# A change to a kernel

A Trainium2 kernel in raw Bass. Each change is traced through the code before it is run; then its result is given, and at the end why.

## The inputs

From the reference program:

~~~python
D_MODEL = 1024
BATCH = 1
SEQ = 256
DEPTH = 1
ATT_HEADS = 16
ATT_KV_HEADS = 2
ATT_HEAD_DIM = 64
WINDOW = 128
ROPE_DIM = ATT_HEAD_DIM // 4
ROPE_THETA = 500000.0
ML_HEADS = 8
ML_QK_DIM = 64
ML_V_DIM = 128
ML_CHUNK = 64
GATE_CAP = 15.0
PEER_HEADS = 8
PEER_KEY_DIM = 128
N_KEYS = 128
N_EXPERTS = N_KEYS * N_KEYS
PEER_TOPK = 16
PEER_TOKEN_BLOCK = 128
EPS = 1e-6
ATT_Q_W = ATT_HEADS * ATT_HEAD_DIM
ATT_KV_W = ATT_KV_HEADS * ATT_HEAD_DIM
ML_QK_W = ML_HEADS * ML_QK_DIM
ML_V_W = ML_HEADS * ML_V_DIM
IN_SPLITS = (ATT_Q_W, ATT_KV_W, ATT_KV_W, ML_QK_W, ML_QK_W, ML_V_W, ML_HEADS, ML_HEADS, ML_V_W, D_MODEL, D_MODEL)
IN_WIDTH = ATT_Q_W + 2 * ATT_KV_W + 2 * ML_QK_W + 2 * ML_V_W + 2 * ML_HEADS + 2 * D_MODEL
SB_HEADS = 8
SB_HEAD_DIM = 64
SB_WIDTH = SB_HEADS * SB_HEAD_DIM
Q_BLOCK = 128
HG_HEADS = 4
HG_KEY_DIM = 128
HG_VAL_DIM = 128
HG_KEY_WIDTH = HG_HEADS * HG_KEY_DIM
HG_WIDTH = HG_HEADS * HG_VAL_DIM
HG_CHUNK = 64
MIX_WIDTH = SB_WIDTH + HG_WIDTH
def setup_inputs(seed=0):
    out = dict(first_inputs(seed))
    for name, value in second_inputs(seed + 1).items():
        if name != "x":
            out[name + "_2"] = value
    return out
def setup_inputs(seed=0):
    import zlib
    import numpy as np
    out = dict(_drawn_inputs(seed))
    spreads = {}
    factors = {'ml_i_bias': 8.0,
     'q_norm_gain': 6.15,
     'k_norm_gain': 6.124,
     'attn_sinks': 28.399,
     'ml_out_norm_gain': 3.222,
     'norm1_g_2': 4.511,
     'q_norm_g_2': 25.824,
     'k_norm_g_2': 27.954,
     'lb_table_2': 3.214,
     'hg_norm_g_2': 8.0,
     'norm2_g_2': 13.508}
    for name, (base, spread) in spreads.items():
        noise = np.random.default_rng([zlib.crc32(name.encode()), seed]).standard_normal(out[name].shape)
        drawn = base * np.exp(spread * noise) if base else spread * noise
        out[name] = __import__('jax').numpy.asarray(drawn.astype(out[name].dtype))
    for name, factor in factors.items():
        out[name] = (out[name] * factor).astype(out[name].dtype)
    return out
~~~

## The kernel

This version passes the check below. Parts that the changes do not touch are left out, as marked.

~~~python
from contextlib import ExitStack
import numpy as np
import concourse.bass as bass
from concourse import mybir
F32 = mybir.dt.float32
R32 = mybir.dt.float32r
U32 = mybir.dt.uint32
I32 = mybir.dt.int32
ALU = mybir.AluOpType
ACT = mybir.ActivationFunctionType
AX = mybir.AxisListType.X
P = 128
S = 256
NB = S // P
D = 1024
KT = D // P
# ... lines 17 to 19 left out
ROPE = AD // 4
RH = ROPE // 2
ROPE_THETA = 500000.0
MH, MQ, MV = 8, 64, 128
# ... lines 24 to 33 left out
MI0 = MV0 + MH * MV
MF0 = MI0 + MH
MO0 = MF0 + MH
# ... lines 37 to 49 left out
CW = 512
# ... lines 51 to 55 left out
HALF = CW // 2
SLOTS = 2
KU = KT // 2
# ... lines 59 to 62 left out
TWO_PI_PARTS = (6.28125, 0.0019352436065673828, 6.357301884918343e-08)
MAGIC = 12582912.0
PI_IN = 3.1415925
def inv_freq():
    return (np.float32(ROPE_THETA) ** (-np.arange(0, ROPE, 2, dtype=np.float32) / np.float32(ROPE))).astype(np.float32)
def build(nc, a, out):
    ctx = ExitStack()
    with ctx:
# ... lines 71 to 73 left out
        def sem(name):
            if name not in made:
                made[name] = ctx.enter_context(nc.semaphore(name))
            return made[name]
# ... lines 78 to 81 left out
        w_hi = sb("w_hi", [P, 2, KT, HALF], R32)
        w_lo = sb("w_lo", [P, 2, KT, HALF], R32)
# ... lines 84 to 87 left out
        hT_hi = sb("hT_hi", [P, KT, S], R32)
# ... lines 89 to 91 left out
        ps = ctx.enter_context(nc.psum_tensor("ps", [P, 8, 512], F32))
        class Area:
            def __init__(self, at=0):
                self.at = at
            def take(self, *shape, dt=F32):
                n = int(np.prod(shape))
# ... lines 98 to 114 left out
        gcol = sb("gcol", [P, 4, KT])
# ... lines 116 to 118 left out
        turn = sb("turn", [P, 4, 2, NB, RH])
        sinks = sb("sinks", [P, AH])
        ifbias = sb("ifbias", [P, 2, MH])
        pos_i = sb("pos_i", [P, NB], I32)
        freq = sb("freq", [P, RH])
# ... lines 124 to 151 left out
        first_hi = Area(at_q).take(KT, HALF + 2 * MH, dt=R32)
        first_lo = Area(at_att).take(KT, HALF + 2 * MH, dt=R32)
        sq = Area(at_gates).take(NB * HALF)
        rt = Area(at_gates + 512).take(4, NB, 4, RH)
# ... lines 156 to 197 left out
        def at(first, *shape, dt=F32):
            return Area(first).take(*shape, dt=dt)
# ... lines 200 to 242 left out
        ang = sb("ang", [P, 4, NB, RH])
        cs = sb("cs", [P, 2, NB, RH])
        posf = sb("posf", [P, NB])
# ... lines 246 to 253 left out
        def pick_row(k, first, n):
            if k in ARENA_PICKS:
                return rows_a[:, ARENA_PICKS.index(k), first:first + n]
            if k == XN_ROW:
                return xn[:].rearrange("p a b -> p (a b)")[:, first:first + n]
            return rows_w[:, RING_ROWS.index(k), first:first + n]
# ... lines 260 to 264 left out
        w1 = wview(a["w_in"])
# ... lines 266 to 271 left out
        def add_columns(name, w, c0):
            add_split(name, *[w[:, :, c0 + g * HALF:c0 + (g + 1) * HALF] for g in range(2)])
        add_split("kv", w1[:, :, AK0:MQ0])
        for nm, c0, c1 in (("aq", AQ0, AK0), ("mq", MQ0, MK0), ("mk", MK0, MV0), ("mv", MV0, MI0), ("mo", MO0, GA0), ("gates", GA0, W1N)):
            for c in range(c0, c1, CW):
                add_columns(nm, w1, c)
# ... lines 278 to 294 left out
        for nm, t in (("branch_sb", 0), ("branch_hg", KU)):
            add_split(nm, *[v[:, t:t + KU, g * CW:(g + 1) * CW] for g in range(2)])
# ... lines 297 to 314 left out
        FLAT = ("down", "branch_sb", "branch_hg")
# ... lines 316 to 322 left out
                per_slot[n % SLOTS, g] = per_slot.get((n % SLOTS, g), 0) + 16
                loads[n, g] = per_slot[n % SLOTS, g]
        def slot_sem(n, g):
            return sem(f"w_loaded{n % SLOTS}{'ab'[g]}")
        def raw_half(n, g):
            half = ring[:, n % SLOTS, :, :].rearrange("p t c -> p (t c)")
            if n == 0:
                return half[:, 0:KT * (HALF + 2 * MH)].rearrange("p (t c) -> p t c", c=HALF + 2 * MH)
            half = half[:, g * KT * HALF:(g + 1) * KT * HALF]
            return half.rearrange("p (t c) -> p t c", c=HALF)
        def split_units(n, g):
            cols = HALF if chunks[n][0] in FLAT else chunks[n][1][g].shape[2] + (2 * MH if n == 0 else 0)
            return [(unit[n, g] + v, slice(v * KU, (v + 1) * KU), cols) for v in range(2)]
        def hi_of(n, u):
# ... lines 337 to 344 stand in the diff
                    act.wait_ge(slot_sem(n, g), loads[n, g])
                if n == 0 and t.start == 0:
                    act.wait_ge(sem("gate_cols"), 16)
                if u >= 4:
                    act.wait_ge(sem("unit_used"), u - 3)
                act.activation(hi_of(n, u)[:, t, 0:cols], raw_half(n, g)[:, t, 0:cols], ACT.Copy).then_inc(sem("hi_ready"), 1)
                if n == NPEER and g == 0 and first == 0:
                    break
        def lower_parts(pool, n, g):
            for u, t, cols in split_units(n, g):
                pool.wait_ge(sem("hi_ready"), u + 1)
                pool.tensor_tensor(lo_of(n, u)[:, t, 0:cols], raw_half(n, g)[:, t, 0:cols], hi_of(n, u)[:, t, 0:cols].bitcast(F32),
                                   ALU.subtract).then_inc(sem("lo_ready"), 1)
        def halves_of(first, last):
            return [(n, g) for n in range(first, last) for g in range(len(chunks[n][1]))]
# ... lines 360 to 392 left out
        def _(sp):
            for b in range(NB):
                sp.dma_start(xres[:, b, :], a["x"][b * P:(b + 1) * P, :]).then_inc(sem(f"x_loaded{b}"), 16)
            for n, (nm, views) in enumerate(chunks):
# ... lines 397 to 401 left out
                if n == NO1:
                    sp.wait_ge(sem("in_turned"), TURNED_HM + 4)
# ... lines 404 to 407 left out
                for g, v in enumerate(views):
# ... lines 409 to 412 left out
                    if nm == "down":
                        to = raw_half(n, g).rearrange("p (r t) c -> p r (t c)", r=2)
                    elif nm in FLAT:
                        to = raw_half(n, g).rearrange("p t c -> p (t c)").rearrange("p (t c) -> p t c", c=CW)
                    else:
                        to = raw_half(n, g)[:, :, 0:v.shape[2]]
                    if n in (0, NPEER) and g == 0:
                        sp.dma_start(to[:, 0:KU, :], v[:, 0:KU, :]).then_inc(sem(f"unit_loaded{n}"), 16)
                        to, v = to[:, KU:KT, :], v[:, KU:KT, :]
# ... lines 422 to 435 left out
        def _(pool):
            step = [0]
            def link(ins):
                step[0] += 1
                ins.then_inc(sem("pool_step"), 1)
                pool.wait_ge(sem("pool_step"), step[0])
# ... lines 442 to 449 left out
            pool.affine_select(out=mask_band[:, 0, :], in_=mask_band[:, 0, :], compare_op=ALU.is_gt, fill=NEG, base=0,
# ... lines 451 to 464 left out
            def masks_stick():
                pool.memset(mask_str[:], 0.0)
                link(pool.memset(tri[:], 1.0))
                pool.affine_select(out=mask_str[:], in_=mask_str[:], compare_op=ALU.is_gt, fill=NEG, base=0,
# ... lines 469 to 519 left out
        def _(pe):
            n_half = [0]
            def begin_half(evac, first, apart=0):
                h = n_half[0]
                if h - first >= LB + apart:
                    pe.wait_ge(sem(evac), h - first - LB + 1 - apart)
                elif h - first >= LB:
                    pe.wait_ge(sem("qk_left"), h - first - LB + 1)
                n_half[0] += 1
                return ps[:, (h - first + (2 if apart else 0)) % LB, :]
            def split_half(n, g, tok, bank, x_hi=hT_hi, x_lo=hT_lo, mixed=None, fresh=None):
                for u, ts, cols in split_units(n, g):
# ... lines 532 to 535 left out
                    for t in range(ts.start, ts.stop):
                        if fresh is not None:
                            pe.wait_ge(sem("in_low"), fresh + max(t + 1, 2))
                        for j in range(2):
                            js = slice(j * P, (j + 1) * P)
                            if tok:
                                to = bank[:, j * cols:(j + 1) * cols] if n else ps[:, 2 + j, 0:cols]
                                parts = ((x_hi[:, t, js], hi[:, t, 0:cols]), (x_hi[:, t, js], lo[:, t, 0:cols]), (x_lo[:, t, js], hi[:, t, 0:cols]))
# ... lines 544 to 551 left out
            for b in range(NB):
                for t in range(KT):
# ... lines 554 to 556 left out
                    if b and t % 2:
                        ins.then_inc(sem("in_turned"), 1)
# ... lines 559 to 647 left out
                    ins.then_inc(sem("ml_qk"), 1)
            def turn_hm(_):
                for t in range(KT):
                    pe.wait_ge(sem("hm_tok"), t + 1)
                    for b in range(NB):
                        ins = pe.transpose(ps[:, 4 + t // 2, (t % 2) * S + b * P:(t % 2) * S + (b + 1) * P], hs[:, b, t, :], ident[:])
                    if t % 2:
                        ins.then_inc(sem("in_turned"), 1)
            def turn_x2(i):
                pe.wait_ge(sem("x2_ready"), i + 1)
                for t in (2 * i, 2 * i + 1):
                    for b in range(NB):
                        ins = pe.transpose(ps[:, 4 + i, (t % 2) * S + b * P:(t % 2) * S + (b + 1) * P], xres[:, b, t * P:(t + 1) * P], ident[:])
                ins.then_inc(sem("in_turned"), 1)
# ... lines 662 to 667 stand in the diff
                    if k:
                        pe.wait_ge(sem("p1_evac"), N1H + k - 3 - NQK)
                    else:
                        pe.wait_ge(sem("att_split"), NATT)
                    split_half(n, g, False, ps[:, ABANK[k], :], attT_hi, attT_lo)
                for what, k in after1[i]:
                    do[what](k)
            for k, (n, g) in enumerate(halves_of(NML, NO1)):
                split_half(n, g, False, ps[:, 4 + k, :], hmT_hi, hmT_lo, fresh=None if k else LOW_HM)
            for i, (n, g) in enumerate(halves_of(NO1, NQUERY)):
                split_half(n, g, True, ps[:, ABANK[i], :], mixT_hi, mixT_lo, 0)
                if i:
                    turn_x2(i - 1)
# ... lines 681 to 692 left out
            def first_query(n, g):
                for j in range(2):
                    to = ps[:, ABANK[3 * j], 0:S]
                    js = slice(j * P, (j + 1) * P)
                    for u, ts, cols in split_units(n, g):
# ... lines 698 to 700 left out
                        for t in range(ts.start, ts.stop):
                            if j == 0:
                                pe.wait_ge(sem("in_low"), LOW_X2 + max(t + 1, 2))
                            pe.matmul(to, hi[:, t, js], hT_hi[:, t, :], start=(t == 0), stop=False, skip_group_check=True)
                            pe.matmul(to, hi[:, t, js], hT_lo[:, t, :], start=False, stop=False, skip_group_check=True)
                            ins = pe.matmul(to, lo[:, t, js], hT_hi[:, t, :], start=False, stop=(t == KT - 1), skip_group_check=True)
# ... lines 707 to 725 left out
            def turn_scaled(b):
                pe.wait_ge(sem("r3_ready"), 2 * b + 1)
                for t in range(KT):
# ... lines 729 to 731 left out
                    if t % 2:
                        ins.then_inc(sem("in_turned"), 1)
# ... lines 734 to 832 left out
            for v, (x_hi, x_lo) in enumerate(((osbT_hi, osbT_lo), (ohgT_hi, ohgT_lo))):
                if v:
                    pe.wait_ge(sem("ohg_ready"), 1)
                for g in range(2):
                    for u, _, _ in split_units(N2 + v, g):
                        pe.wait_ge(sem("lo_ready"), u + 1)
                        hi, lo = [w[:, u // 2 % 2].rearrange("p a c -> p (a c)").rearrange("p (t c) -> p t c", c=CW) for w in (w_hi, w_lo)]
                        for j in range(4):
                            to = ps[:, 4 * v + 2 * g + j // 2, (j % 2) * S:(j % 2 + 1) * S]
                            js = slice(j * P, (j + 1) * P)
                            for t in range(2 * (u % 2), 2 * (u % 2) + 2):
                                for e, (still, moving) in enumerate(((hi[:, t, js], x_hi[:, t, :]), (hi[:, t, js], x_lo[:, t, :]), (lo[:, t, js], x_hi[:, t, :]))):
                                    ins = pe.matmul(to, still, moving, start=(t == 0 and j % 2 == 0 and e == 0), stop=(t == KU - 1 and e == 2),
# ... lines 846 to 848 left out
            def turn_sum(i):
# ... lines 850 to 853 left out
                ins.then_inc(sem("in_turned"), 1)
# ... lines 855 to 859 left out
            def last_down(c):
                n, g = down_half[c]
                pe.wait_ge(sem("hid_ready"), c + 1)
                units = [u for u, _, _ in split_units(n, g)]
# ... lines 864 to 874 left out
            def down(c):
                n, g = down_half[c]
                pe.wait_ge(sem("hid_ready"), c + 1)
                for u, _, _ in split_units(n, g):
# ... lines 879 to 893 left out
                    split_half(n, g, False, ps[:, (2 * c + g) % 4, :], fresh=None if c or g else LOW_X4)
                    if c == 0 and g == 0:
                        pe.wait_ge(sem("r4_ready"), 1)
                        pe.wait_ge(sem("in_low"), LOW_X4 + 2)
                        for b in range(NB):
                            ins = pe.matmul(ps[:, 4, b * P:(b + 1) * P], ones[:], diag_r[:, b, :], start=True, stop=True)
                        ins.then_inc(sem("rbc_done"), 1)
                if c % 2 or c == NFF - 1:
                    for e in range(c - c % 2, c + 1):
                        (last_down if e == NFF - 1 else down)(e)
        @block.scalar
        def _(act):
            step = [0]
            def link(ins):
# ... lines 908 to 917 stand in the diff
                act.wait_ge(sem(f"x_loaded{b}"), 16)
# ... lines 919 to 929 stand in the diff
            seen = [chunks[n][0] for n in range(N2)]
            def leave1(n, g):
                h = unit[n, g] // 2
                nm = chunks[n][0]
                c = seen[:n].count(nm)
                act.wait_ge(sem("unit_used"), unit[n, g] + 2)
                bank = ps[:, (h + 2) % LB, :]
                col = c * CW + g * HALF
                by_block = bank.rearrange("p (b c) -> p b c", b=NB)
                if nm == "kv":
                    act.activation(p1[:, :, AV0:MQ0], ps[:, 2:4, AKV * AD:HALF], ACT.Copy)
                    act.activation(p1[:, :, MQ0:MQ0 + 2 * MH], ps[:, 2:4, HALF:HALF + 2 * MH], ACT.Copy).then_inc(sem("gates_left"), 1)
                    act.activation(sq[:, 0:NB * AKV * AD].rearrange("p (b c) -> p b c", b=NB), ps[:, 2:4, 0:AKV * AD],
# ... lines 943 to 947 left out
                if nm in ("mq", "mk"):
                    dst = mqT if nm == "mq" else mkT
                    ins = act.activation(dst[:, 2 * g:2 * g + 2, :], bank.rearrange("p (a b) -> p a b", a=2), ACT.Copy)
                elif nm == "mv":
                    ins = act.activation(mva[:, :, 4 * c + 2 * g:4 * c + 2 * g + 2, 0:MV], bank.rearrange("p (b h v) -> p b h v", b=NB, v=MV), ACT.Copy)
                elif nm == "mo":
                    ins = act.activation(mo[:, :, col:col + HALF], by_block, ACT.Copy)
# ... lines 955 to 959 left out
            def sines(_):
                act.wait_ge(sem("angles"), 1)
                act.activation(cs[:], ang[:, 2:4, :, :], ACT.Sin).then_inc(sem("sines"), 1)
                act.wait_ge(sem("gates_raw"), 1)
                act.activation(gt[:, 2:4, :, :], gt[:, 0:2, :, :], ACT.Tanh, scale=1.0 / CAP).then_inc(sem("gates_tanh"), 1)
                act.preload_act_table_set(LOG_EXP)
            def qk_root(i):
                act.wait_ge(sem("qk_ms"), i + 1)
                n = NB * (4 if i else AKV)
                link(act.activation(hst[:, 1, 0:n], hst[:, 0, 0:n], ACT.Ln, scale=1.0 / AD, bias=eps_col[:, 0:1]))
                act.activation(hst[:, 2, 0:n], hst[:, 1, 0:n], ACT.Exp, scale=-0.5).then_inc(sem("qk_root"), 1)
            def turn_qk(b):
                act.wait_ge(sem("qk_turned"), b + 1)
                for j in range(2):
                    act.activation(qT[:, 4 * j:4 * j + 4, b * P:(b + 1) * P], ps[:, 4 + j, :].rearrange("p (a b) -> p a b", a=4), ACT.Copy,
                                   scale=qkcol[:, 0:1])
                act.activation(kT[:, :, b * P:(b + 1) * P], ps[:, 6, 0:S].rearrange("p (a b) -> p a b", a=2), ACT.Copy,
                               scale=qkcol[:, 1:2]).then_inc(sem("qkT_ready"), 1)
            def attend(k):
                if k >= 3:
                    act.wait_ge(sem("att_done"), k - 2)
                if 2 <= k < NATT + 2:
                    act.wait_ge(sem("probs_turned"), k - 1)
                    for m in range(2):
                        ins = act.activation(pt[:, 4 * m:4 * m + 4, :], ps[:, 6 + m, :].rearrange("p (a b) -> p a b", a=4), ACT.Copy)
                    ins.then_inc(sem("probsT"), 1)
                if k >= 3:
                    b, h0, n = ATT_GROUPS[k - 3]
                    act.activation(attT_hi[:, h0 // 2:(h0 + n) // 2, b * P:(b + 1) * P],
                                   ps[:, 3, 0:n * AD].rearrange("p (a b) -> p a b", b=P), ACT.Copy).then_inc(sem("att_hi"), 1)
# ... lines 990 to 996 left out
            def gates_soft(_):
                act.wait_ge(sem("gates_cap"), 1)
                link(act.activation(gt[:, 2, :, :], gt[:, 1, :, :], ACT.Exp, scale=-1.0))
                act.activation(gt[:, 3, :, :], gt[:, 2, :, :], ACT.Ln, bias=1.0).then_inc(sem("gates_soft"), 1)
            def gate_rows(_):
                act.wait_ge(sem("m_rows"), 1)
                act.activation(rows[:, 3, :], ps[0:MH, 4, S:2 * S], ACT.Copy).then_inc(sem("rows_gates"), 1)
            def row_exp(_):
                act.activation(rows[:, 5, :], rows[:, 5, :], ACT.Exp, scale=-1.0).then_inc(sem("rows_ready"), 1)
            def spread(part):
                if part == 0:
                    act.wait_ge(sem("m_spread"), 1)
                    act.activation(aT[:], ps[:, 3, 0:NB * MH].rearrange("p (a b) -> p a b", a=NB), ACT.Copy)
                    link(act.activation(em[:], ps[:, 3, NB * MH:2 * NB * MH].rearrange("p (a b) -> p a b", a=NB), ACT.Copy))
                    act.wait_ge(sem("wl_masked"), 1)
                for h in ((0, 1, 2), (3, 4, 5), (6, 7))[part]:
                    act.activation(wl[:, h, 0:2, :], wl[:, h, 0:2, :], ACT.Exp, bias=aT[:, 0, h:h + 1])
                    act.activation(wl[:, h, 2, :], wl[:, h, 2, :], ACT.Exp, bias=aT[:, 1, h:h + 1]).then_inc(sem("wl_ready"), 1)
            def memory(j):
                for h in (2 * j - 2, 2 * j - 1):
                    act.wait_ge(sem("num_done"), h + 1)
                    bank = ps[:, 6 + h % 2, 0:2 * (MV + 1)].rearrange("p (a b) -> p a b", a=2)
                    act.activation(hraw[:, :, h, :], bank, ACT.Copy)
# ... lines 1020 to 1023 left out
            def hm_root(_):
                act.preload_act_table_set(LOG_EXP)
                act.wait_ge(sem("hm_var"), 1)
                link(act.activation(den[:, 2, :, :], den[:, 3, :, :], ACT.Ln, scale=1.0 / MV, bias=eps_col[:, 0:1]))
                act.activation(den[:, 2, :, :], den[:, 2, :, :], ACT.Exp, scale=-0.5).then_inc(sem("hm_root"), 1)
# ... lines 1029 to 1038 left out
            for part in range(3):
                act1[6 + part].append((spread, part))
# ... lines 1041 to 1048 left out
            for i, (n, g) in enumerate(halves1[0:N1H]):
                leave1(n, g)
                upper_parts(act, *halves1[i + 2])
                for part, k in act1[i]:
                    part(k)
            act.preload_act_table_set(LOG_EXP)
            upper_parts(act, *halves1[N1H + 2])
            for t in range(KT):
                act.wait_ge(sem("in_turned"), TURNED_HM + t // 2 + 1)
                act.activation(hmT_hi[:, t, :], ps[:, 4 + t // 2, (t % 2) * S:(t % 2 + 1) * S], ACT.Copy,
                               scale=mlgain[:, t:t + 1]).then_inc(sem("in_hi"), 1)
            upper_parts(act, *halves1[N1H + 3])
            def upper_mix1(k):
                act.wait_ge(sem("mixed_sum"), k + 1)
                act.activation(mixT_hi[:, 2 * k:2 * k + 2, :], ps[:, 4 + k, :].rearrange("p (a b) -> p a b", a=2), ACT.Copy).then_inc(sem("mixed_hi"), 1)
            def upper_x2(i):
                act.wait_ge(sem("in_turned"), TURNED_X2 + i + 1)
                for t in (2 * i, 2 * i + 1):
                    act.activation(hT_hi[:, t, :], ps[:, 4 + i, (t % 2) * S:(t % 2 + 1) * S], ACT.Copy, scale=gcol[:, 1, t:t + 1]).then_inc(sem("in_hi"), 1)
            def squares_x2(i):
                act.wait_ge(sem("x2_ready"), i + 1)
                for b in range(NB):
                    act.activation(sqx[:, b, i, :], xres[:, b, i * HALF:(i + 1) * HALF], ACT.Square, accum_out=ssq[:, b, i:i + 1]).then_inc(sem("x_sq"), 1)
            def leave_query(q, h, n):
                act.activation(qpT[:, h:h + n, :], ps[:, ABANK[q], 0:n * S].rearrange("p (a b) -> p a b", a=n), ACT.Copy).then_inc(sem("q_evac"), 1)
            upper_parts(act, NML, 0)
            upper_parts(act, NML, 1)
            upper_parts(act, NML + 1, 0)
            upper_mix1(0)
            upper_parts(act, NML + 1, 1)
            upper_mix1(1)
            upper_parts(act, NO1, 0)
            upper_mix1(2)
            upper_parts(act, NO1, 1)
            upper_mix1(3)
            upper_parts(act, NO1 + 1, 0)
            upper_parts(act, NO1 + 1, 1)
            upper_x2(0)
            squares_x2(0)
            upper_parts(act, NQUERY, 0)
# ... lines 1089 to 1092 left out
            upper_parts(act, NQUERY, 1)
# ... lines 1094 to 1096 left out
            act.activation(scr[0][:, 0, :, :], ps[:, 6:8, 0:NKEY], ACT.Copy).then_inc(sem("scr_ready"), 1)
            squares_x2(2)
            squares_x2(3)
            def leave_scores(r):
                act.wait_ge(sem("key_scores"), r + 2)
                h = r % NR * PR
                first = 0 if r else 1
                act.activation(scr[r // NR][:, h + first:h + PR, :, :].rearrange("p h q k -> p q h k"),
                               ps[:, 4 + 2 * (r % 2):6 + 2 * (r % 2), first * NKEY:PR * NKEY].rearrange("p q (h k) -> p q h k", k=NKEY),
                               ACT.Copy).then_inc(sem("scr_ready"), 1)
            for r, (n, g) in enumerate(halves_of(NQUERY, NPEER)):
# ... lines 1108 to 1113 left out
                for half in halves_of(NQUERY, NPEER)[r + 2:r + 3]:
                    upper_parts(act, *half)
                if r == 0:
                    act.wait_ge(sem("x_sq"), 4 * NB)
                    for b in range(NB):
                        ins = act.activation(sqx[:, b, 0, 0:4], ssq[:, b, :], ACT.Copy, accum_out=ms[:, b:b + 1])
                    link(ins)
                    link(act.activation(ms[:], ms[:], ACT.Ln, scale=1.0 / D, bias=eps_col[:, 0:1]))
                    act.activation(rr[:], ms[:], ACT.Exp, scale=-0.5).then_inc(sem("r_ready"), 1)
# ... lines 1123 to 1125 left out
            def gate_exp(r):
                act.wait_ge(sem("best_shifted"), r + 1)
                x = gates[:, r * PR * TOPK:(r + 1) * PR * TOPK]
                act.activation(x, x, ACT.Exp, scale=rr[:, r // NR:r // NR + 1]).then_inc(sem("best_exp"), 1)
            def weights_of(g, k, n):
# ... lines 1131 to 1133 left out
                for i in range(k, k + n):
                    ins = act.activation(wgt[:, o, i:i + 1], gates[:, g * TOPK + i:g * TOPK + i + 1], ACT.Copy, scale=gelu[:, o, i:i + 1])
# ... lines 1136 to 1139 left out
                for i in range(k, k + n):
# ... lines 1141 to 1143 left out
                    act.activation(diag[:, p % 4, :], ident[:], ACT.Copy, scale=wgt[:, o, i:i + 1]).then_inc(sem("diag_ready"), 1)
            def leave_first(_):
                act.wait_ge(sem("row_free"), PICKS // NB)
                act.activation(xres[:, 0, :], ps[:, 6:8, :].rearrange("p a b -> p (a b)"), ACT.Copy).then_inc(sem("x3_left"), 1)
# ... lines 1148 to 1150 left out
                link(act.activation(ms[:, 0:1], ssq[:, 0, 0:1], ACT.Ln, scale=1.0 / D, bias=eps_col[:, 0:1]))
                act.activation(rr[:, 0:1], ms[:, 0:1], ACT.Exp, scale=-0.5).then_inc(sem("r_ready"), 1)
            def upper_x3(b, t):
                act.wait_ge(sem("in_turned"), TURNED_X3 + 4 * b + t // 2 + 1)
                bs = slice(b * P, (b + 1) * P)
                act.activation(hT_hi[:, t, bs], ps[:, t // 2, (t % 2) * S + b * P:(t % 2) * S + (b + 1) * P], ACT.Copy,
                               scale=gcol[:, 2, t:t + 1]).then_inc(sem("in_hi"), 1)
# ... lines 1158 to 1173 left out
            upper_parts(act, NPEER, 0)
            act.preload_act_table_set(LOG_EXP)
            act.wait_ge(sem("x3_sq"), 2)
            link(act.activation(ms[:, 1:2], ssq[:, 1, 0:1], ACT.Ln, scale=1.0 / D, bias=eps_col[:, 0:1]))
            act.activation(rr[:, 1:2], ms[:, 1:2], ACT.Exp, scale=-0.5).then_inc(sem("r_ready"), 1)
            upper_parts(act, NPEER, 0, 1)
            for t in range(KT):
                upper_x3(1, t)
            upper_parts(act, NPEER, 1)
            def leave2(n, g):
# ... lines 1184 to 1190 left out
                cols = slice(g * HALF, (g + 1) * HALF)
                if nm == "qk":
                    ins = act.activation(qk2[:, :, c * CW + g * HALF:c * CW + (g + 1) * HALF], by_block, ACT.Copy)
                elif nm == "v":
                    ins = act.activation(v2[:, :, cols], by_block, ACT.Copy)
                elif nm == "hv":
                    ins = act.activation(hv[:, :, cols], by_block, ACT.Copy)
                elif nm == "g2":
                    t = 2 * (h - 14)
                    ins = act.activation(sg2[t // KT][:, t % KT:t % KT + 2, :], bank2, ACT.Copy)
                else:
                    dst = {"hq": hq, "hf": hf, "hg": hg}[nm]
                    ins = act.activation(dst[:, 2 * g:2 * g + 2, :], bank2, {"hq": ACT.Silu, "hf": ACT.Sigmoid, "hg": ACT.Copy}[nm])
                ins.then_inc(sem("p2_evac"), 1)
            def turn_sb(_):
                act.wait_ge(sem("sb_turned"), 1)
                for j in range(4):
                    ins = act.activation(qkT2[:, 2 * j:2 * j + 2, :], ps[:, 4 + j, :].rearrange("p (a b) -> p a b", a=2), ACT.Copy,
                                         scale=sbgain[:, j // 2:j // 2 + 1])
# ... lines 1210 to 1213 left out
            def log_f(_):
# ... lines 1215 to 1217 left out
                for h in range(HH):
                    ins = act.activation(hf[:, h, :], hf[:, h, :], ACT.Ln, scale=lbs[:, 3, h:h + 1], bias=lbs[:, 0, h:h + 1])
                ins.then_inc(sem("logf_ready"), 1)
            def soft(k):
# ... lines 1222 to 1224 left out
                act.activation(e, e, ACT.Exp, scale=-1.0).then_inc(sem("soft_exp"), 1)
# ... lines 1226 to 1229 left out
            def decay(k):
# ... lines 1231 to 1233 left out
                act.activation(x[:, :, 0, :], x[:, :, 0, :], ACT.Exp, scale=-1.0)
# ... lines 1235 to 1238 left out
            def osb(k):
                act.wait_ge(sem("osb_done"), k + 1)
                act.activation(osbT_hi[:, k, :], ps[:, 3, 0:S], ACT.Copy).then_inc(sem("osb_hi"), 1)
# ... lines 1242 to 1248 left out
            def o_scale(_):
                act.wait_ge(sem("osq_summed"), 1)
                act.preload_act_table_set(LOG_EXP)
                for b in range(NB):
                    ins = act.activation(orr[:, b, :, :], ps[:, 6 + b, :].rearrange("p (a b) -> p a b", a=HH), ACT.Ln, scale=1.0 / HV, bias=eps_col[:, 0:1])
                link(ins)
                act.activation(orr, orr, ACT.Exp, scale=-0.5).then_inc(sem("o_scaled"), 1)
# ... lines 1256 to 1279 left out
            for i, (n, g) in enumerate(halves2):
                leave2(n, g)
                upper_parts(act, *next2[i + 2])
                for part, k in act2[i]:
                    part(k)
            def upper_mix(k):
                act.wait_ge(sem("mixed_sum"), 4 + k + 1)
                act.activation(mixT2_hi[:, 2 * k:2 * k + 2, :], ps[:, 4 + k, :].rearrange("p (a b) -> p a b", a=2), ACT.Copy).then_inc(sem("mixed_hi"), 1)
            def upper_x4(i):
                act.wait_ge(sem("in_turned"), TURNED_X4 + i + 1)
                for t in (2 * i, 2 * i + 1):
                    act.activation(hT_hi[:, t, :], ps[:, 4 + i, (t % 2) * S:(t % 2 + 1) * S], ACT.Copy, scale=gcol[:, 3, t:t + 1]).then_inc(sem("in_hi"), 1)
            def squares_x4(i):
                act.wait_ge(sem("x4_ready"), i + 1)
                for b in range(NB):
                    act.activation(sqj[:, b, i, :], xres[:, b, i * HALF:(i + 1) * HALF], ACT.Square, accum_out=ssq[:, b, i:i + 1]).then_inc(sem("x_sq"), 1)
            upper_parts(act, N2 + 1, 0)
            upper_parts(act, N2 + 1, 1)
            upper_parts(act, NOUT, 0)
            upper_mix(0)
            upper_mix(1)
            upper_parts(act, NOUT, 1)
# ... lines 1302 to 1304 left out
            upper_parts(act, NOUT + 1, 0)
            upper_parts(act, NOUT + 1, 1)
            upper_x4(0)
            squares_x4(0)
            upper_parts(act, NFFN, 0)
# ... lines 1310 to 1313 left out
            upper_parts(act, NFFN, 1)
# ... lines 1315 to 1317 left out
            link(act.activation(ms[:], ms[:], ACT.Ln, scale=1.0 / D, bias=eps_col[:, 0:1]))
            act.activation(rr[:], ms[:], ACT.Exp, scale=-0.5).then_inc(sem("r_ready"), 1)
            act.wait_ge(sem("rbc_done"), 1)
            act.activation(rbc, ps[:, 4, 0:S], ACT.Copy).then_inc(sem("rbc_ready"), 1)
            def hidden_hi(c):
# ... lines 1323 to 1325 left out
                act.activation(hid_hi[:, c % 4, :, :], ps[:, (2 * c + 1) % 4, :].rearrange("p (a b) -> p a b", a=2), ACT.Copy).then_inc(sem("hid_hi"), 1)
            c = 0
            for i, (n, g) in enumerate(ffn_halves):
                for half in ffn_halves[i + 2:i + 3]:
                    upper_parts(act, *half)
                if chunks[n][0] == "gate_up" and g == 0:
                    act.wait_ge(sem("gate_scaled"), c + 1)
                    act.activation(silu[:, c % 2, :, :], silu[:, c % 2, :, :], ACT.Silu).then_inc(sem("silu_ready"), 1)
                elif chunks[n][0] == "gate_up":
                    hidden_hi(c)
                    c += 1
        @block.vector
        def _(dve):
            step = [0]
            def link(ins):
# ... lines 1341 to 1365 stand in the diff
                                         in1=hT_hi[:, t, :].bitcast(F32), op0=ALU.mult, op1=ALU.subtract).then_inc(sem("in_low"), 1)
            dve.wait_ge(sem("small_loaded"), NSMALL * 16)
            dve.wait_ge(sem("gates_left"), 1)
            mif = p1[:, :, MQ0:MQ0 + 2 * MH]
            for k in range(2):
                ins = dve.tensor_tensor(gt[:, k, :, :], mif[:, :, k * MH:(k + 1) * MH], ifbias[:, k:k + 1, :].broadcast_to([P, NB, MH]), ALU.add)
            ins.then_inc(sem("gates_raw"), 1)
            for first in (0, AD):
                dve.memset(qkcol[first:first + ROPE, :], 1.0)
            dve.wait_ge(sem("sines"), 1)
            for k, (wave, side) in enumerate(((0, 0), (1, 1), (0, 1), (1, 0))):
                ins = dve.tensor_tensor(turn[:, k, :, :, :], cs[:, wave, :, :].unsqueeze(1).broadcast_to([P, 2, NB, RH]),
                                        qkgain[:, :, side * RH:(side + 1) * RH].unsqueeze(2).broadcast_to([P, 2, NB, RH]), ALU.mult)
            link(ins)
            def qk_squares(i):
                n = NB * (4 if i else AKV)
                dve.wait_ge(sem("qk_squared"), i + 1)
                dve.tensor_reduce(hst[:, 0, 0:n], sq[:, 0:n * AD].rearrange("p (h d) -> p h d", d=AD), AX, ALU.add).then_inc(sem("qk_ms"), 1)
            def qk_rotate(i):
                n = 4 if i else AKV
                bank = ps[:, (i + 2) % LB, :].rearrange("p (b c) -> p b c", b=NB) if i else ps[:, 2:4, 0:AKV * AD]
                first = (i - 1) * HALF if i else AK0
                to = p1[:, :, first:first + n * AD].rearrange("p b (h d) -> p b h d", d=AD)
# ... lines 1389 to 1393 left out
                x1, x2 = to[:, :, :, 0:RH], to[:, :, :, RH:ROPE]
                for k, x in enumerate((x1, x2, x2, x1)):
                    ins = dve.tensor_tensor(rt[:, k, :, 0:n, :], x, turn[:, k, 0 if i else 1, :, :].unsqueeze(2).broadcast_to([P, NB, n, RH]), ALU.mult)
                link(ins)
                dve.tensor_tensor(x1, rt[:, 0, :, 0:n, :], rt[:, 1, :, 0:n, :], ALU.subtract)
                ins = dve.tensor_tensor(x2, rt[:, 2, :, 0:n, :], rt[:, 3, :, 0:n, :], ALU.add)
# ... lines 1400 to 1419 left out
            link(dve.tensor_tensor_scan(b_row, one_row, raw_f, 0.0, ALU.mult, ALU.add))
            link(dve.tensor_tensor(d_row, raw_i, b_row, ALU.subtract))
            link(dve.tensor_tensor_scan(m_row, d_row, one_row, 0.0, ALU.max, ALU.mult))
            dve.tensor_tensor(rows[:, 5, :], b_row, m_row, ALU.add)
# ... lines 1424 to 1430 left out
            for j in range(4):
                bank = ps[:, 4 + j, :].rearrange("p (h b c) -> p h b c", h=2, b=2)
                dve.tensor_copy(wl[:, 2 * j:2 * j + 2, 1, :], bank[:, :, 1, :])
                dve.tensor_tensor(wl[:, 2 * j:2 * j + 2, 0, :], bank[:, :, 0, :], mi3.broadcast_to([P, 2, P]), ALU.add)
                ins = dve.tensor_tensor(wl[:, 2 * j:2 * j + 2, 2, :], bank[:, :, 1, :], mi3.broadcast_to([P, 2, P]), ALU.add)
            ins.then_inc(sem("wl_masked"), 1)
            def scores_in(k):
# ... lines 1438 to 1444 left out
                for i in range(2):
                    ins = dve.scalar_tensor_tensor(out=x[:, i::2, :], in0=ps[:, 4 + i, :].rearrange("p (a b) -> p a b", b=nk),
                                                   scalar=AD ** -0.5, in1=m3.broadcast_to([P, n // 2, nk]), op0=ALU.mult, op1=ALU.add)
# ... lines 1448 to 1453 left out
                dve.tensor_tensor(a_[:, 3, 0:n], snk, a_[:, 0, 0:n], ALU.subtract).then_inc(sem("row_max"), 1)
            def normalize(k):
# ... lines 1456 to 1459 left out
                link(dve.tensor_tensor(a_[:, 5, 0:n], a_[:, 2, 0:n], a_[:, 4, 0:n], ALU.add))
                link(dve.reciprocal(a_[:, 0, 0:n], a_[:, 5, 0:n]))
                dve.tensor_tensor(x, x, a_[:, 0, 0:n].unsqueeze(2).broadcast_to([P, n, nk]), ALU.mult).then_inc(sem("probs"), 1)
            def att_low(k):
# ... lines 1464 to 1466 left out
                dve.tensor_tensor(attT_lo[:, t, b * P:(b + 1) * P], ps[:, 3, 0:n * AD].rearrange("p (a b) -> p a b", b=P),
                                  attT_hi[:, t, b * P:(b + 1) * P].bitcast(F32), ALU.subtract).then_inc(sem("att_split"), 1)
# ... lines 1469 to 1504 left out
            for t in range(KT):
                dve.wait_ge(sem("in_hi"), HI_HM + t // 2 * 2 + 2)
                dve.scalar_tensor_tensor(out=hmT_lo[:, t, :], in0=ps[:, 4 + t // 2, (t % 2) * S:(t % 2 + 1) * S], scalar=mlgain[:, t:t + 1],
                                         in1=hmT_hi[:, t, :].bitcast(F32), op0=ALU.mult, op1=ALU.subtract).then_inc(sem("in_low"), 1)
            for k in range(4):
                gate_att(k)
            def mix_low(k):
                dve.wait_ge(sem("mixed_hi"), k + 1)
                t = slice(2 * k, 2 * k + 2)
                dve.tensor_tensor(mixT_lo[:, t, :], ps[:, 4 + k, :].rearrange("p (a b) -> p a b", a=2),
                                  mixT_hi[:, t, :].bitcast(F32), ALU.subtract).then_inc(sem("mixed"), 1)
            for k, (n, g) in enumerate(halves_of(NML, NO1)):
# ... lines 1517 to 1520 left out
                dve.tensor_tensor(bank, ps[:, ABANK[k], :].rearrange("p (a b) -> p a b", a=2), sgm[:, t, :], ALU.add).then_inc(sem("mixed_sum"), 1)
# ... lines 1522 to 1524 left out
            def add_half(i, n, g, ready, bank):
                dve.wait_ge(sem("unit_used"), unit[n, g] + 2)
                x = xres[:, :, i * HALF:(i + 1) * HALF]
                dve.tensor_tensor(x, x, ps[:, bank, :].rearrange("p (b c) -> p b c", b=NB), ALU.add).then_inc(sem(ready), 1)
            def lower_x2(i):
                for t in (2 * i, 2 * i + 1):
                    dve.wait_ge(sem("in_hi"), HI_X2 + 2 * i + 2)
                    dve.scalar_tensor_tensor(out=hT_lo[:, t, :], in0=ps[:, 4 + i, (t % 2) * S:(t % 2 + 1) * S], scalar=gcol[:, 1, t:t + 1],
                                             in1=hT_hi[:, t, :].bitcast(F32), op0=ALU.mult, op1=ALU.subtract).then_inc(sem("in_low"), 1)
# ... lines 1534 to 1559 left out
            def route_pairs(r, heads=(0, PR)):
                hs, n = slice(*heads), heads[1] - heads[0]
                flat = "p a b c -> p (a b c)"
                dve.tensor_copy(tif[:, hs, :, :].rearrange(flat), ti[:, hs, :, :].rearrange(flat))
                link(dve.tensor_tensor(candidates(r, heads).rearrange("p h (i j) -> p h i j", i=TOPK),
                                       tv[:, hs, 0, :].unsqueeze(3).broadcast_to([P, n, TOPK, TOPK]),
                                       tv[:, hs, 1, :].unsqueeze(2).broadcast_to([P, n, TOPK, TOPK]), ALU.add))
# ... lines 1567 to 1579 left out
            def route_rows(r, heads=(0, PR)):
# ... lines 1581 to 1587 left out
                for p in range(2):
# ... lines 1589 to 1593 left out
                    link(dve.tensor_reduce(exf[:, p, e], picked[:, hs, :, :].rearrange("p h k i -> p (h k) i"), AX, ALU.add))
                link(dve.scalar_tensor_tensor(out=exf[:, 2, e], in0=exf[:, 0, e], scalar=float(NKEY), in1=exf[:, 1, e], op0=ALU.mult, op1=ALU.add))
                dve.tensor_copy(idx[:, b, (h0 + heads[0]) * TOPK:(h0 + heads[1]) * TOPK], exf[:, 2, e]).then_inc(sem("routed"), 1)
                ins = dve.tensor_tensor(gate4[:, r, hs, :], bv[:, hs, :], bv[:, hs, 0:1].broadcast_to([P, n, TOPK]), ALU.subtract)
# ... lines 1598 to 1610 left out
            def finish_gates(r):
                dve.wait_ge(sem("best_exp"), r + 1)
                link(dve.tensor_reduce(gsum[:, 0, :], gate4[:, r, :, :], AX, ALU.add))
# ... lines 1614 to 1616 left out
            def lower_x3(b, t):
                dve.wait_ge(sem("in_hi"), HI_X3 + KT * b + t // 2 * 2 + 2)
                bs = slice(b * P, (b + 1) * P)
                return dve.scalar_tensor_tensor(out=hT_lo[:, t, bs], in0=ps[:, t // 2, (t % 2) * S + b * P:(t % 2) * S + (b + 1) * P],
                                                scalar=gcol[:, 2, t:t + 1], in1=hT_hi[:, t, bs].bitcast(F32), op0=ALU.mult, op1=ALU.subtract)
# ... lines 1622 to 1636 left out
            for g in range(NB * PH):
# ... lines 1638 to 1640 left out
                for k in range(TOPK):
                    dve.wait_ge(sem(f"row{k}"), 16 * (g + 1))
                    row = pick_row(k, 0, D)
                    dve.tensor_tensor_reduce(row, row, h2[:, g // PH, :], 1.0, 0.0, ALU.mult, ALU.add,
# ... lines 1645 to 1672 left out
            dve.tensor_tensor(lbs[:, 1:3, :], lbt[:], lbs[:, 0:1, :].broadcast_to([P, 2, HH]), ALU.subtract).then_inc(sem("lb_shifted"), 1)
# ... lines 1674 to 1685 left out
            dve.tensor_scalar(hst2[:, 0, :, :], hst2[:, 0, :, :], 1.0 / SD, EPS, ALU.mult, ALU.add).then_inc(sem("sb_ms"), 1)
# ... lines 1687 to 1709 left out
            def diff(k):
# ... lines 1711 to 1714 left out
                if L <= 32:
                    dve.tensor_tensor(x, b, b[:, :, L - 1:L].broadcast_to([P, HH * S // (2 * L), 2 * L]), ALU.subtract).then_inc(sem("diff_ready"), 1)
                    return
                n = HH * S // P
                if L == 64:
                    dve.tensor_copy(x[:, :, L:P], b[:, :, L:P])
                    dve.tensor_tensor(x[:, :, 0:L], b[:, :, 0:L], b[:, :, L - 1:L].broadcast_to([P, n, L]), ALU.subtract).then_inc(sem("diff_ready"), 1)
# ... lines 1722 to 1727 left out
                dve.tensor_tensor(x[:, :, 0, :], b[:, :, 0, :], ctot.unsqueeze(2).broadcast_to([P, HH, 64]), ALU.subtract).then_inc(sem("diff_ready"), 1)
# ... lines 1729 to 1745 left out
            def soft_max(_):
                dve.wait_ge(sem("sp_ln"), 1)
                fz = "p k a b -> p (k a b)"
                dve.scalar_tensor_tensor(out=sp_.rearrange(fz), in0=zm.rearrange(fz), scalar=0.0, in1=sp_.rearrange(fz), op0=ALU.max, op1=ALU.add).then_inc(sem("sp_ready"), 1)
            def log_w(k):
                dve.wait_ge(sem("rest_done"), k + 1)
                dve.tensor_tensor(zm[:, k, :, :], zm[:, k, :, :], ps[:, 4:6, 0:3 * P], ALU.subtract).then_inc(sem("logw_ready"), 1)
            def osb_low(k):
                dve.wait_ge(sem("osb_hi"), k + 1)
                dve.tensor_tensor(osbT_lo[:, k, :], ps[:, 3, 0:S], osbT_hi[:, k, :].bitcast(F32), ALU.subtract).then_inc(sem("osb_split"), 1)
# ... lines 1756 to 1797 left out
            for v in range(2):
                dve.wait_ge(sem("g2_ready"), v + 1)
                for k in range(4):
# ... lines 1801 to 1806 left out
                    else:
                        link(dve.tensor_tensor(sg2[1][:, t, :], bank, sg2[1][:, t, :], ALU.mult))
                        dve.tensor_tensor(bank, ps[:, k, :].rearrange("p (a b) -> p a b", a=2), sg2[1][:, t, :], ALU.add).then_inc(sem("mixed_sum"), 1)
                        if k % 2:
                            for i in (k - 1, k):
                                dve.wait_ge(sem("mixed_hi"), 4 + i + 1)
                                ti_ = slice(2 * i, 2 * i + 2)
                                dve.tensor_tensor(mixT2_lo[:, ti_, :], ps[:, 4 + i, :].rearrange("p (a b) -> p a b", a=2),
                                                  mixT2_hi[:, ti_, :].bitcast(F32), ALU.subtract).then_inc(sem("mixed"), 1)
            def lower_x4(i):
                for t in (2 * i, 2 * i + 1):
                    dve.wait_ge(sem("in_hi"), HI_X4 + 2 * i + 2)
                    dve.scalar_tensor_tensor(out=hT_lo[:, t, :], in0=ps[:, 4 + i, (t % 2) * S:(t % 2 + 1) * S], scalar=gcol[:, 3, t:t + 1],
                                             in1=hT_hi[:, t, :].bitcast(F32), op0=ALU.mult, op1=ALU.subtract).then_inc(sem("in_low"), 1)
# ... lines 1821 to 1827 left out
            dve.tensor_reduce(ms[:], ssq[:], AX, ALU.add).then_inc(sem("x4_sum"), 1)
# ... lines 1829 to 1833 left out
            for c in range(NFF):
# ... lines 1835 to 1843 left out
                dve.tensor_tensor(hid_lo[:, c % 4, :, :], up, hid_hi[:, c % 4, :, :].bitcast(F32), ALU.subtract).then_inc(sem("hid_ready"), 1)
            for b in range(NB):
                for e in range(2):
                    es = slice(e * CW, (e + 1) * CW)
                    dve.wait_ge(sem("down_done"), 2 * b + e + 1)
                    dve.scalar_tensor_tensor(out=xres[:, b, es], in0=ps[:, 4 + 2 * b + e, :], scalar=rr[:, b:b + 1], in1=xres[:, b, es],
                                             op0=ALU.mult, op1=ALU.add).then_inc(sem("x5_ready"), 1)
# ... lines 1851 to 1893 left out
~~~

## The check

Each version is built for the chip and then run in the instruction-level simulator with its race detector on. The run must end, and the outputs must be finite and agree with the reference within bounds. A version can fail by a data race, a semaphore race, a deadlock, NaN or inf, wrong values, a read of memory that it has not written, or a refusal by the build. The simulator fills memory that was never written with NaN and refuses most reads of bytes that still belong to an earlier tile.

## Change 1, to the kernel above

~~~diff
--- before.py
+++ after.py
@@ -337,8 +337,8 @@
             return w_hi[:, u // 2 % 2] if n else first_hi
         def lo_of(n, u):
             return w_lo[:, u // 2 % 2] if n else first_lo
-        def upper_parts(act, n, g, first=0):
-            for u, t, cols in split_units(n, g)[first:]:
+        def upper_parts(act, n, g, first=0, last=2):
+            for u, t, cols in split_units(n, g)[first:last]:
                 if n in (0, NPEER) and g == 0 and t.start == 0:
                     act.wait_ge(sem(f"unit_loaded{n}"), 16)
                 else:
@@ -662,6 +662,8 @@
             do = {"turn_qk": turn_qk, "attend": attend, "gate_rows": gate_rows, "spread": spread, "memory": memory, "turn_hm": turn_hm}
             for i, (n, g) in enumerate(halves1[0:N1H + 4]):
                 if i < N1H:
+                    if i == 2:
+                        pe.wait_ge(sem("angles"), 1)
                     split_half(n, g, chunks[n][0] in ("aq", "kv", "mv", "mo"), begin_half("p1_evac", 0, NQK), fresh=None if i else 0)
                 else:
                     k = i - N1H
@@ -908,10 +910,10 @@
                 step[0] += 1
                 ins.then_inc(sem("act_step"), 1)
                 act.wait_ge(sem("act_step"), step[0])
+            act.dma_start(raw_half(0, 0)[:, :, HALF:HALF + 2 * MH], w1[:, :, MI0:MO0]).then_inc(sem("gate_cols"), 16)
             for t, v in (("pos", pos_i[:]), ("freq", freq[:])):
                 act.dma_start(v, a[t]).then_inc(sem("pos_loaded"), 16)
             act.dma_start(gcol[:], a["gcol"]).then_inc(sem("gain_loaded"), 16)
-            act.dma_start(raw_half(0, 0)[:, :, HALF:HALF + 2 * MH], w1[:, :, MI0:MO0]).then_inc(sem("gate_cols"), 16)
             act.preload_act_table_set(LOG_EXP)
             act.wait_ge(sem("ident_ready"), 1)
             for b in range(NB):
@@ -919,11 +921,15 @@
                 link(act.activation(xn1[:, b, :], xres[:, b, :], ACT.Square, accum_out=ss[:, b:b + 1]))
                 link(act.activation(ms[:, b:b + 1], ss[:, b:b + 1], ACT.Ln, scale=1.0 / D, bias=eps_col[:, 0:1]))
                 act.activation(rr[:, b:b + 1], ms[:, b:b + 1], ACT.Exp, scale=-0.5).then_inc(sem("r_ready"), 1)
-            upper_parts(act, 0, 0)
+            def upper_x1(first):
+                for t in range(first, first + KU):
+                    act.wait_ge(sem("in_turned"), t // 2 + 1)
+                    act.activation(hT_hi[:, t, :], ps[:, 4 + t // 2, (t % 2) * S:(t % 2 + 1) * S], ACT.Copy, scale=gcol[:, 0, t:t + 1]).then_inc(sem("in_hi"), 1)
+            upper_parts(act, 0, 0, 0, 1)
             act.wait_ge(sem("gain_loaded"), 16)
-            for t in range(KT):
-                act.wait_ge(sem("in_turned"), t // 2 + 1)
-                act.activation(hT_hi[:, t, :], ps[:, 4 + t // 2, (t % 2) * S:(t % 2 + 1) * S], ACT.Copy, scale=gcol[:, 0, t:t + 1]).then_inc(sem("in_hi"), 1)
+            upper_x1(0)
+            upper_parts(act, 0, 0, 1)
+            upper_x1(KU)
             upper_parts(act, *halves1[1])
             act.wait_ge(sem("masks_ready"), 1)
             act.wait_ge(sem("small_loaded"), NSMALL * 16)
@@ -1341,25 +1347,29 @@
                 step[0] += 1
                 ins.then_inc(sem("dve_step"), 1)
                 dve.wait_ge(sem("dve_step"), step[0])
-            dve.wait_ge(sem("pos_loaded"), 2 * 16)
-            link(dve.tensor_copy(posf[:], pos_i[:]))
-            for b in range(NB):
-                link(dve.tensor_scalar(ang[:, 0, b, :], freq[:], posf[:, b:b + 1], None, ALU.mult))
-            flat = [ang[:, k, :, :].rearrange("p a b -> p (a b)") for k in range(4)]
-            link(dve.tensor_scalar(flat[1], flat[0], 1.0 / (2 * np.pi), MAGIC, ALU.mult, ALU.add))
-            link(dve.tensor_scalar(flat[1], flat[1], MAGIC, None, ALU.subtract))
-            for part in TWO_PI_PARTS:
-                link(dve.scalar_tensor_tensor(out=flat[0], in0=flat[1], scalar=-part, in1=flat[0], op0=ALU.mult, op1=ALU.add))
-            link(dve.tensor_scalar(flat[1], flat[0], np.pi / 2, None, ALU.add))
-            link(dve.tensor_scalar(flat[2], flat[1], np.pi, -2 * np.pi, ALU.is_gt, ALU.mult))
-            link(dve.tensor_tensor(flat[1], flat[1], flat[2], ALU.add))
-            link(dve.tensor_scalar(flat[2], flat[1], PI_IN, -PI_IN, ALU.min, ALU.max))
-            dve.tensor_scalar(flat[3], flat[0], PI_IN, -PI_IN, ALU.min, ALU.max).then_inc(sem("angles"), 1)
-            for b in range(NB):
+            def scaled_x1(b):
                 dve.wait_ge(sem("r_ready"), b + 1)
                 for c in range(2):
                     dve.tensor_scalar(xn1[:, b, c * CW:(c + 1) * CW], xres[:, b, c * CW:(c + 1) * CW], rr[:, b:b + 1], None,
                                       ALU.mult).then_inc(sem("xn_ready"), 1)
+            scaled_x1(0)
+            dve.wait_ge(sem("pos_loaded"), 2 * 16)
+            link(dve.tensor_copy(posf[:], pos_i[:]))
+            turn0, turns = [ps[:, 1, k * NB * RH:(k + 1) * NB * RH] for k in range(2)]
+            whole, wrap = [ang[:, k, :, :].rearrange("p a b -> p (a b)") for k in range(2)]
+            for b in range(NB):
+                ins = dve.tensor_scalar(turn0[:, b * RH:(b + 1) * RH], freq[:], posf[:, b:b + 1], None, ALU.mult)
+            link(ins)
+            scaled_x1(1)
+            link(dve.tensor_scalar(turns, turn0, 1.0 / (2 * np.pi), MAGIC, ALU.mult, ALU.add))
+            link(dve.tensor_scalar(whole, turns, MAGIC, None, ALU.subtract))
+            for part in TWO_PI_PARTS:
+                link(dve.scalar_tensor_tensor(out=turn0, in0=whole, scalar=-part, in1=turn0, op0=ALU.mult, op1=ALU.add))
+            link(dve.tensor_scalar(turns, turn0, np.pi / 2, None, ALU.add))
+            link(dve.tensor_scalar(wrap, turns, np.pi, -2 * np.pi, ALU.is_gt, ALU.mult))
+            link(dve.tensor_tensor(turns, turns, wrap, ALU.add))
+            dve.tensor_scalar(ang[:, 2, :, :].rearrange("p a b -> p (a b)"), turns, PI_IN, -PI_IN, ALU.min, ALU.max)
+            dve.tensor_scalar(ang[:, 3, :, :].rearrange("p a b -> p (a b)"), turn0, PI_IN, -PI_IN, ALU.min, ALU.max).then_inc(sem("angles"), 1)
             for t in range(KT):
                 dve.wait_ge(sem("in_hi"), t // 2 * 2 + 2)
                 dve.scalar_tensor_tensor(out=hT_lo[:, t, :], in0=ps[:, 4 + t // 2, (t % 2) * S:(t % 2 + 1) * S], scalar=gcol[:, 0, t:t + 1],
~~~

### Trace

1. The diff by hunk.
 - `upper_parts` gains `last=2` and slices `[first:last]`.
 - PE, loop over `halves1`: before half i == 2, `pe.wait_ge(sem("angles"), 1)`.
 - ACT: the `gate_cols` DMA moves ahead of the pos, freq and gcol DMAs on the same queue.
 - ACT: `upper_parts(act, 0, 0)` is cut into units 0 and 1, interleaved with `upper_x1(0)` and `upper_x1(KU)`, which write `hT_hi` and increment `in_hi`.
 - DVE: `scaled_x1(b)` now runs around the angle chain; `turn0` and `turns` live in PSUM bank 1, `whole` and `wrap` in `ang[:, 0:2]`; several links are dropped; `angles` still counts 1.

2. `upper_parts`. `split_units` returns two entries, so `[first:2]` equals the former `[first:]`. The call `(0, 0, 0, 1)` takes unit 0 and `(0, 0, 1)` takes unit 1. The later call `upper_parts(act, NPEER, 0)` keeps its own break after the first unit, and `(NPEER, 0, 1)` takes the second. The break tests `n == NPEER`, so n = 0 is untouched. Closed.

3. Unit order for n = 0. Unit 0 has `t.start == 0`: it waits `unit_loaded0` at 16 and `gate_cols` at 16. Unit 1 waits `slot_sem(0, 0)` at `loads[0, 0]`. Its gate columns come from the same `gate_cols` DMA, already waited for by ACT. `hi_ready` is incremented by unit 0 and then unit 1, so `hi_ready >= u + 1` still identifies units in order, with only `in_hi` increments between them.

4. Can splitting the conversions form a cycle? ACT issues unit 0, four hT activations, unit 1, four more.
 - `in_turned` 1 and 2 come from PE transposes of block 1, after DVE's `scaled_x1(1)`. PE's transposes precede its `split_half`, so they do not depend on `hi_ready`.
 - Unit 1 needs only the SP DMA, whose target is the separate half-chunk; the SP loads for n = 0 have no visible wait on ACT.
 - Pool's `lower_parts` for unit 1 waits `hi_ready` at 2, which ACT reaches after `in_turned` 2.
 No edge runs back from these to later ACT work. Closed.

5. `in_hi` counts against DVE. DVE waits `t // 2 * 2 + 2`: for t = 0 it is 2, t = 3 it is 4, t = 4 it is 6, t = 7 it is 8. ACT increments once per t in ascending order, so a pair per bank is finished before DVE reads that bank. ACT and DVE thus do not read bank 4 + t//2 together: DVE reads bank 4 after both of ACT's bank-4 reads. The order of waits `in_turned >= t // 2 + 1` is unchanged (1, 1, 2, 2, then 3, 3, 4, 4).

6. DMA reorder on ACT. Three semaphores: `gate_cols` 16, `pos_loaded` 32, `gain_loaded` 16, each still with its own increments. The two pos DMAs share a semaphore and the wait is for the total of 32, so no partial count can pass. `gate_cols` writes columns HALF to HALF + 2*MH of the ring view while SP's DMAs write columns 0 to HALF; these are disjoint. The tile is read only after both. Closed.

7. `scaled_x1(0)` on DVE. It waits `r_ready >= 1`, given by ACT's Exp for block 0 after `x_loaded0`. It reads `xres`, `rr[:, 0:1]`, writes `xn1[:, 0, :]`. ACT's Square wrote `xn1[:, 0, :]` as scratch, and it is ordered by the link chain before Exp. ACT's block 1 Square touches `xn1[:, 1, :]` and `rr[:, 1:2]`, other bytes. `xn_ready` gets 2, then 2 more in `scaled_x1(1)`, the same four in the same order as PE's turns want them (b outer). Could ACT's progress depend on `angles` before `r_ready`? ACT needs `ident_ready` and `x_loaded` only; no.

8. Legality of the PSUM operands. `turn0 = ps[:, 1, 0:NB*RH]`: NB = 2, AD = 64, ROPE = 16, RH = 8, so 16 fp32 words; `turns` is words 16 to 32 of bank 1. VectorE writes 4-byte dtypes to PSUM, at 4-byte offsets. Two inputs from PSUM in one VectorE instruction would be read wrongly (the Trainium skill's PSUM page: the second is read as zeros). Check each:
 - `tensor_scalar(turn0[b], freq, posf)`: both SBUF.
 - `tensor_scalar(turns, turn0)`: one PSUM input.
 - `tensor_scalar(whole, turns)`: one.
 - `scalar_tensor_tensor(in0=whole, in1=turn0)`: SBUF and PSUM.
 - `tensor_scalar(turns, turn0)`, `tensor_scalar(wrap, turns)`: one each.
 - `tensor_tensor(turns, turns, wrap)`: one PSUM, one SBUF.
 - the two clamps: one each.
 Legal throughout.

9. The dependencies in the DVE chain. `posf` is linked. The b loop writes `turn0` halves 0:8 and 8:16, disjoint, and only the second carries a link. Does the link on the second cover the first? The wait is for `dve_step`, incremented on the second's completion; the Trainium skill calls VectorE's queue strict FIFO and says the next op does not start until the pipe empties. The first is therefore finished when the second completes.
 `scaled_x1(1)` sits between and touches none of it. Then turns, whole, three parts, turns, wrap, turns are each linked. The rewrite of `turns` by `turn0 + pi/2` follows the linked read by `whole`. The first clamp has no increment; it reads `turns` and writes `ang[:, 2]`. The second increments `angles` on `ang[:, 3]`. ACT's `sines` reads `ang[:, 2:4]` after `angles >= 1`. The same FIFO completion covers the first clamp.

10. Arithmetic. Rounding to a whole number of turns uses MAGIC in two instructions: written fp32 `turns`, then subtracted; PSUM stores fp32, so the rounding holds. `whole` times −part adds to `turn0`. Formerly flat[1] held the whole turns, flat[0] the reduced angle; the cosine was `flat[2]` and the sine `flat[3]`. The new `ang[:, 2]` and `ang[:, 3]` hold the same values. Same result.

11. Who else uses bank 1 at that time? LB is hidden, but `leave1` uses `ps[:, (h + 2) % LB, :]`, `h = unit // 2`. Half 0 ("kv") uses `ps[:, 2 + j]`, banks 2 and 3. Transposes of h use banks 4 to 7. Scores banks 4 to 7 later. With `begin_half(..., apart=NQK)`, half h uses `(h + 2) % LB`; half 1 is bank 3 % LB, half 2 is 4 % LB.
 If LB = 4, half 1 is bank 3, half 2 is bank 0, half 3 is bank 1. If LB = 3, half 1 is bank 0 and half 2 is bank 1. The kv half in banks 2 and 3 with half 1 at bank 3 would need a wait on kv leaving; with LB = 3, half 1 at bank 0 and half 2 at bank 1. The attention output uses bank 3 (`ps[:, 3, 0:n * AD]`) while projections run, which fits LB = 3. The guard sits at i == 2, the first half in bank 1 under LB = 3, and is early enough under LB = 4.

12. Does any matmul write bank 1 before half 2? For n = 0 `split_half` writes `ps[:, 2 + j, 0:cols]`. PE's transposes for the first turn go into banks read by ACT as `4 + t // 2`, and half 1 goes to bank 0 or 3. Other engines: `leave1` reads the half it evacuates; half 0 reads banks 2:4. `qk_rotate(0)` reads 2:4 and follows the chain on DVE. No use of bank 1 is met before the guard.

13. Is the guard complete? `angles` fires with the last clamp, the last access of bank 1; the previous clamp's read of bank 1 is complete by DVE FIFO. `sem("angles")` is now waited by PE and ACT, both `>= 1`, with one increment and no clear shown. Cycle test: DVE's chain waits `r_ready` and `pos_loaded` only, neither behind PE half 2. Closed.

14. The first turn's `in_turned` waits and `has_written`. DVE's writes do not set the bits; half 2 in bank 1 starts its group with `start` in lines left out, as before. If the first matmul clears, old angles do not add. The same code opens every later half over stale PSUM data left by earlier halves, so the start flags already must not depend on the content of the bank.

15. NaN in bank 1: `turn0` is written in full (16 words) before `turns` reads it, and `turns` in full before `whole`. `wrap` is written before its read. `ang[:, 0:2]` has only those readers shown.

16. Forecast: no fault survives. The riskiest new access is VectorE's use of bank 1 beside PE's projection halves; `pe.wait_ge(sem("angles"), 1)` at i == 2 closes it, resting on LB being 3 or 4, which the hidden line fixes. Remaining risk is there and in the unlinked first clamp and first product.

Verdict before the run: it passes the check (chance of passing: 86 in 100).

### Result

The version passed the check.

## Why change 1 passed

A near version failed with a data race:

~~~text
RaceCondition: Single-core race (core 0)
READ(ps) without proper synchronization with prior op WRITE(ps) which is DVE instruction #4, but this READ is only synchronized with DVE instructions through #3.
Prior Instruction I-10549 : DVE TensorScalarPtr wait:S[dve_step]>=1 out=[dt.float32@ps_set+512:[[4096, 128], [1, 8]]] in=[dt.float32@freq_set:[[8, 128], [1, 8]], dt.float32@posf_set:[[2, 128], [1, 1]]] op0=AluOpType.mult reverse0=False op1=AluOpType.bypass reverse1=False apply_transpose=False is_tensor_scalar_addr=False is_scalar_tensor_tensor=False is_tensor_tensor_scan=False negate_second_output=False 
[cut]
~~~

From that version to this one:

~~~diff
--- before.py
+++ after.py
@@ -1360,4 +1360,5 @@
             for b in range(NB):
                 ins = dve.tensor_scalar(turn0[:, b * RH:(b + 1) * RH], freq[:], posf[:, b:b + 1], None, ALU.mult)
+            link(ins)
             scaled_x1(1)
             link(dve.tensor_scalar(turns, turn0, 1.0 / (2 * np.pi), MAGIC, ALU.mult, ALU.add))
~~~

The near version broke in the rotary angle chain, whose `turn0` and `turns` are now kept in PSUM bank 1. `turn0` is written by two `tensor_scalar` products of 8 words each, and `turns` is then computed from all 16 words. In this version `link(ins)` follows the loop, so DVE waits for the second product's increment before `scaled_x1(1)` and before that read.

The near version lacks only that line. Counting DVE instructions, `scaled_x1(0)` gives #1 and #2, the `posf` copy #3 and the products #4 and #5. The message names the write of `ps_set+512`, 8 words, as #4 and says the READ is synchronized only through #3, which is the copy's link. The reader is likely the `turns` instruction. The rule behind the message: a DVE read of what DVE wrote needs a wait that covers the write or an explicit drain, and program order does not count. The VectorE page agrees that its DRAIN does not make a same-engine read-after-write safe. One link suffices for both products, as the passing run shows: #4 carries no increment, yet the wait on #5 satisfies the checker.

Against PE, `pe.wait_ge(sem("angles"), 1)` at `i == 2` holds back half 2; which half first uses bank 1 depends on `LB`, whose value is not printed.

The trace in hindsight. The forecast was right. Step 9 decided it: the link on the second product covers the first. Its warrant is false as put: "the next op does not start until the pipe empties". The VectorE page adds that an op that is not held starts earlier, and that the DRAIN is no visibility fence.

Step 7, "ACT needs `ident_ready` and `x_loaded` only": its links also wait on `act_step`. Step 13, "waits `r_ready` and `pos_loaded` only": its links also wait on `dve_step`. Neither adds a cycle. Step 7 also has block 1's Square touch `rr[:, 1:2]`: the Square writes `xn1[:, 1, :]` and `ss[:, 1:2]`, and it is the Exp that writes `rr[:, 1:2]`; the bytes are still disjoint from those of `scaled_x1(0)`. The "several links" of step 1 are two, the first product's and the first clamp's.

Steps 11, 12 and 16 guess `LB` as 3 or 4, and step 14 rests on left-out start flags. The pass settles for the simulator the doubts of step 16: bank 1 and the unlinked first product and first clamp. It settles nothing about the chip.

To carry over. When a DVE chain is regrouped and per-instruction links are dropped, check that a wait still covers the last of the unlinked writes before the first DVE read of them, even with other DVE instructions between.
